# A change to a kernel

A Trainium2 kernel in raw Bass. Each change is traced through the code before it is run; then its result is given, and at the end why.

## The inputs

From the reference program:

~~~python
D_MODEL = 1024
BATCH = 1
SEQ = 128
DEPTH = 1
DEC_BATCH = 1
DEC_SEQ = 512
PAST_LEN = 128
GRID_W = 64
POS_BASE = 10000.0
N_DIR = 2
CONV_W = 4
LN_EPS = 1e-5
RMS_EPS = 1e-6
H_A = 4
DK_A = 128
DV_A = 128
QK_A = H_A * DK_A
W_A = H_A * DV_A
QKV_A = 2 * QK_A + W_A
CHUNK_A = 64
W_B = 512
NB_B = 4
BW_B = W_B // NB_B
LRU_C = 8.0
H_C = 4
DK_C = 128
DV_C = 128
QK_C = H_C * DK_C
W_C = H_C * DV_C
CHUNK_C = 64
N_GROUPS = 4
E_PER_GROUP = 8
N_EXPERTS = N_GROUPS * E_PER_GROUP
TOP_K = 2
D_EXPERT = 256
DN_ALPHA = (2 * DEPTH) ** 0.25
DN_BETA = (8 * DEPTH) ** -0.25
IN_SIZES = (QKV_A, W_B, W_A, N_DIR * H_A, N_DIR * H_A, W_B, QK_C, QK_C, W_C, W_C, N_DIR * H_C, N_DIR * H_C, 3 * D_MODEL)
N_IN = sum(IN_SIZES)
kernel_name = 'hybrid_bidir_deltanet_rglru_mlstm_hmoe_step'
~~~

The reference program's inputs, by name, type and shape:

~~~text
x_prompt: float32 [1, 128, 1024]
x_sample: float32 [1, 512, 1024]
state_delta: float32 [1, 1, 2, 4, 128, 128]
state_lru: float32 [1, 1, 2, 512]
state_mlstm_C: float32 [1, 1, 2, 4, 128, 128]
state_mlstm_n: float32 [1, 1, 2, 4, 128]
state_mlstm_m: float32 [1, 1, 2, 4]
c: float32 [1, 1024]
c_ctx: float32 [1024]
w_mod: float32 [1, 1024, 6144]
b_mod: float32 [1, 6144]
w_in: float32 [1, 1024, 8224]
conv_a: float32 [1, 4, 1536]
delta_a_log: float32 [1, 2, 4]
delta_dt_bias: float32 [1, 2, 4]
delta_norm: float32 [1, 128]
conv_b_w: float32 [1, 4, 512]
conv_b_b: float32 [1, 512]
lru_wa: float32 [1, 2, 4, 128, 128]
lru_ba: float32 [1, 2, 512]
lru_wx: float32 [1, 2, 4, 128, 128]
lru_bx: float32 [1, 2, 512]
lru_lambda: float32 [1, 2, 512]
mlstm_bi: float32 [1, 2, 4]
mlstm_bf: float32 [1, 2, 4]
mlstm_norm: float32 [1, 512]
w_pa: float32 [1, 512, 1024]
w_pb: float32 [1, 512, 1024]
w_pc: float32 [1, 512, 1024]
w_out: float32 [1, 1024, 1024]
ln1_g: float32 [1, 1024]
ln1_b: float32 [1, 1024]
ln2_g: float32 [1, 1024]
ln2_b: float32 [1, 1024]
w_rg: float32 [1, 1024, 4]
b_rg: float32 [1, 4]
w_re: float32 [1, 1024, 32]
b_re: float32 [1, 32]
w_e1: float32 [1, 32, 1024, 256]
w_e3: float32 [1, 32, 1024, 256]
w_e2: float32 [1, 32, 256, 1024]
~~~

## The kernel

This version passes the check below. Parts that the changes do not touch are left out, as marked.

~~~python
import math
import concourse.bass as bass
from concourse import mybir
F32 = mybir.dt.float32
I32 = mybir.dt.int32
ALU = mybir.AluOpType
ACT = mybir.ActivationFunctionType
AX = mybir.AxisListType.X
P = 128
D = 1024
KD = D // P
T_CTX, T_LAT = 128, 512
T = T_CTX + T_LAT
# ... lines 14 to 18 left out
NG, EPG = 4, 8
NE = NG * EPG
# ... lines 21 to 25 left out
C_ID, C_TRI, C_ONE, C_NEG, C_SU, C_IOTA, C_COL = 0, 128, 384, 512, 768, 896, 1536
C_TOK1, C_TOKP = C_COL + 8, C_COL + 16
C_SEL = C_COL + 24
N_CONST = C_COL + 32
# ... lines 30 to 36 left out
def tok(tt):
    return slice(tt * P, tt * P + P)
def ctok(tt):
    lo = 0 if tt == 0 else LAT + (tt - 1) * P
    return slice(lo, lo + P)
N_BLOCK = 10
N_MOD = 12
class Steps:
    def __init__(self, nc, name, labels):
        self.sem = nc.alloc_semaphore(name)
# ... lines 47 to 49 left out
    def step(self, *label):
        self.n += 1
        assert self.at[label] == self.n, (label, self.at[label], self.n)
        return self.sem
    def after(self, *label):
        return self.at[label]
# ... lines 56 to 60 left out
    def after(self, *label, turn):
        return (turn + 1) * self.count + self.at[label]
def program(nc, A, O, stop=99):
# ... lines 64 to 73 left out
    bank = [nc.alloc_psum_tensor(f"bank{i}", [P, 512], F32) for i in range(8)]
    def bc(ap, *shape):
        return ap.to_broadcast(list(shape))
    def heads(ap, n=HD):
        return ap.rearrange("p (h i) -> p h i", h=H)
    cst = sb("cst", [P, N_CONST])
# ... lines 80 to 92 left out
    ident = cst[:, C_ID:C_ID + P]
    tri = [cst[:, C_TRI + P * d:C_TRI + P * d + P] for d in range(2)]
    ones = cst[:, C_ONE:C_ONE + P]
    neg = [cst[:, C_NEG + P * d:C_NEG + P * d + P] for d in range(2)]
    col = lambda c: cst[:, c:c + 1]
    ring = sb("ring", [P, RING, 4096])
    landed = [nc.alloc_semaphore(f"block_landed{i}") for i in range(RING)]
    used = nc.alloc_semaphore("mod_half_used")
    stored = nc.alloc_semaphore("stored")
# ... lines 102 to 115 left out
    def mod_columns(pe, out, rows4):
        for j in range(4):
            mm = pe.matmul(out[:, 2 * j:2 * j + 2], rows4[:, P * j:P * j + P], cst[:, C_SEL:C_SEL + 2], start=True, stop=True)
        return mm
    base0 = cursor[0]
    x_sb = sb("x_sb", [P, NT, D])
    pos_r = sb("pos_r", [P, NT - 1, D // 2])
    pos_c = sb("pos_c", [P, D // 2])
# ... lines 124 to 135 left out
    got_cst = nc.alloc_semaphore("got_constants")
    got_lev = nc.alloc_semaphore("got_levels")
    got_x = [nc.alloc_semaphore(f"got_x{i}") for i in range(NT)]
    got_pos = nc.alloc_semaphore("got_pos")
    got_mod = [nc.alloc_semaphore(f"got_mod{i}") for i in range(4)]
    got_ws = nc.alloc_semaphore("got_w_small")
# ... lines 142 to 149 left out
    with nc.Block("ln1", no_gpsimd_drain=True) as block:
        @block.sync
        def _(sp):
            sp.dma_start(cond_in[:], A["cond"]).then_inc(got_cst, 16)
            sp.dma_start(vec[:], A["vecs"]).then_inc(got_cst, 16)
            sp.dma_start(cst[:, 0:P], A["consts"][:, 0:P]).then_inc(got_cst, 16)
            sp.dma_start(cst[:, C_COL:], A["consts"][:, C_COL:]).then_inc(got_cst, 16)
            for t in range(NT):
                sp.dma_start(x_sb[:, t, :], A["xs"][(t - 1) * P:t * P, :] if t else A["xp"]).then_inc(got_x[t], 16)
                if t == 0:
                    sp.dma_start(pos_c[:], A["pos"][0:P, D // 2:]).then_inc(got_pos, 16)
                    sp.dma_start(pos_r[:], A["pos"][:, 0:D // 2].rearrange("(t p) d -> p t d", p=P)).then_inc(got_pos, 16)
# ... lines 162 to 166 left out
            sp.dma_start(cst[:, P:C_COL], A["consts"][:, P:C_COL]).then_inc(got_lev, 16)
# ... lines 168 to 188 left out
        def _(dve):
# ... lines 190 to 194 left out
            for t in range(NT):
                dve.wait_ge(got_x[t], 16)
                if t:
                    if t == 1:
                        dve.wait_ge(got_pos, 32)
                    lo, hi = x_sb[:, t, 0:D // 2], x_sb[:, t, D // 2:]
# ... lines 201 to 213 left out
            for q in range(2):
                dve.wait_ge(ps.sem, ps.after("columns", 2 + q))
                for m in (q, 2 + q):
                    dve.scalar_tensor_tensor(modc[:, 4 * m:4 * m + 4, :], bank[7][:, 8 * m:8 * m + 8].rearrange("p (j c) -> p j c", c=2), 0.5,
                                             bc(vec[:, V_BMOD + 4 * m:V_BMOD + 4 * m + 4].unsqueeze(2), P, 4, 2),
# ... lines 219 to 290 left out
    got_half = nc.alloc_semaphore("got_mod_half")
    got_half2 = nc.alloc_semaphore("got_mod_half2")
    got_lru = nc.alloc_semaphore("got_w_lru")
# ... lines 294 to 339 left out
    with nc.Block("proj1", no_gpsimd_drain=True) as block:
# ... lines 341 to 505 left out
        def _(dve):
# ... lines 507 to 515 left out
            dve.tensor_tensor(spx[:, 0:40].rearrange("p (t s) -> p t s", s=8), smg[:, :, 8:16],
                              bc(row[:, R_DT:R_DT + 8].unsqueeze(1), P, NT, 8), ALU.add).then_inc(v1.step("sm", 1), 1)
            dve.tensor_tensor(spx[:, 40:80].rearrange("p (t s) -> p t s", s=8), smg[:, :, 24:32],
                              bc(row[:, R_BF:R_BF + 8].unsqueeze(1), P, NT, 8), ALU.add).then_inc(v1.step("sm", 2), 1)
            dve.tensor_tensor(smg[:, :, 16:24], smg[:, :, 16:24],
                              bc(row[:, R_BI:R_BI + 8].unsqueeze(1), P, NT, 8), ALU.add).then_inc(v1.step("sm", 3), 1)
# ... lines 522 to 528 left out
            dve.scalar_tensor_tensor(smg[:, :, 8:16], spx[:, 0:40].rearrange("p (t s) -> p t s", s=8), -1.0,
                                     bc(ea[:].unsqueeze(1), P, NT, 8), ALU.mult, ALU.mult).then_inc(v1.step("sm", 7), 1)
# ... lines 531 to 576 left out
            def scan(d, b):
# ... lines 578 to 585 left out
                for i, (lo, hi, init) in enumerate(((0, P, 0.0), (P, T, h0))):
                    sl = slice(lo, hi) if d == 0 else slice(hi - 1, lo - 1 if lo else None, -1)
# ... lines 588 to 599 left out
            def mod_column(m):
                dve.wait_ge(p1.sem, p1.after("columns", m))
                dve.scalar_tensor_tensor(modc[:, 4 * m:4 * m + 4, :], bank[7 if m < 9 else 6][:, 0:8].rearrange("p (m c) -> p m c", c=2), 0.5,
                                         bc(vec[:, V_BMOD + 4 * m:V_BMOD + 4 * m + 4].unsqueeze(2), P, 4, 2),
# ... lines 604 to 669 left out
    rows_sent = nc.alloc_semaphore("decay_rows_sent")
    got_g = [nc.alloc_semaphore(f"got_decay_rows{t}") for t in range(NT)]
    got_r = [nc.alloc_semaphore(f"got_decays_again{d}") for d in range(2)]
    got_s = nc.alloc_semaphore("got_delta_state")
    got_n = nc.alloc_semaphore("got_n_blocks")
    n_sent = nc.alloc_semaphore("n_blocks_sent")
    x_sent = nc.alloc_semaphore("x_blocks_sent")
    got_d = [nc.alloc_semaphore(f"got_inverse{b}") for b in range(2)]
    got_z, got_o = nc.alloc_semaphore("got_z_block"), nc.alloc_semaphore("got_o_block")
# ... lines 679 to 711 left out
    for g in range(NT):
        more = g + 1 < NT
        lp += pair("qk", g) + pair("u", g) + ([("f5", g + 1)] if more else []) + pair("kdu", g) + ([("x5", g + 1)] if more else []) + pair("o", g)
        lp += pair("dT", g + 1) + [("f6", g + 1)] + pair("ks", g + 1) + [("x6", g + 1)] if more else []
        la += pair("egb", g) + pair("qdec", g) + pair("u", g) + ([("f5", g + 1)] + pair("vb", g + 1) + pair("kd", g + 1)
                                                                 + pair("dT", g + 1) + [("f6", g + 1)] if more else [])
        lv += pair("B", g) + pair("qd", g) + pair("qkm", g) + sil("a", g) + pair("s", g) + ([("x5", g + 1)] if more else []) + sil("b", g) + pair("o", g)
        lv += (pair("w", g + 1) + [("x6", g + 1)] if more else []) + sil("c", g)
# ... lines 720 to 736 left out
    with nc.Block("delta", no_gpsimd_drain=True) as block:
        @block.sync
        def _(sp):
# ... lines 740 to 752 left out
            for t in range(NT):
# ... lines 754 to 756 left out
                for r in range(4):
                    b = slice(BS * r, BS * r + BS)
# ... lines 759 to 772 left out
            def load_inverse(g):
# ... lines 774 to 777 left out
                for d in range(2):
                    t = tile_of(g, d)
                    for r in range(4):
                        b = slice(BS * r, BS * r + BS)
                        src = (x_dram if d else xt_dram)[d, t].rearrange("h r i j -> r i h j")[r]
                        sp.dma_start(heads(dt_[g % 2][d][:])[b, :, b], src).then_inc(got_d[g % 2], 16)
                    for r in ((1, 3) if d else (0, 2)):
                        b = slice(BS * r, BS * r + BS)
# ... lines 786 to 808 left out
        def _(pe):
# ... lines 810 to 956 left out
            for g in range(NT):
                more = g + 1 < NT
# ... lines 959 to 971 left out
                if more:
# ... lines 973 to 984 left out
                if more:
# ... lines 986 to 992 left out
                if more:
# ... lines 994 to 1035 left out
        def _(act):
# ... lines 1037 to 1126 left out
            for g in range(NT):
                more = g + 1 < NT
# ... lines 1129 to 1139 left out
                if more:
                    fold("f5", g + 1)
                evac("b", g)
                if more:
                    weigh(g + 1)
                evac("c", g)
                if more:
# ... lines 1147 to 1182 left out
        def _(dve):
# ... lines 1184 to 1236 left out
            for i in range(1, BS - 1):
# ... lines 1238 to 1241 left out
                dve.tensor_tensor(t_, bc(xb[0:NB, :, i + 1:BS, i:i + 1], NB, 2, n, i), bc(xb[0:NB, :, i:i + 1, 0:i], NB, 2, n, i),
# ... lines 1243 to 1287 left out
            for g in range(NT):
                more = g + 1 < NT
# ... lines 1290 to 1316 left out
                if more:
# ... lines 1318 to 1329 left out
                if more:
# ... lines 1331 to 1336 left out
                dve.scalar_tensor_tensor(o_, o_, vec[:, V_DN:V_DN + 1], heads(orms[:, t, :]), ALU.mult, ALU.mult).then_inc(v3.step("on", t), 1)
                dve.wait_ge(v3.sem, v3.after("on", t))
# ... lines 1339 to 1357 left out
    w_out = nc.alloc_sbuf_tensor_at("w_out", [P, KD, D], F32, offset=stage2_keep)
    cursor[0] = max(cursor[0], stage2_keep + KD * D * 4)
# ... lines 1360 to 1376 left out
    rows = nc.alloc_sbuf_tensor_at("rows", [P, 4, 2, D], F32, offset=rows_off)
    mrd = nc.dram_tensor("mod_rows", (64, P), F32, kind="Internal").ap()
    got_c = nc.alloc_semaphore("got_mlstm_state")
    got_ab = [nc.alloc_semaphore(f"got_ab{i}") for i in range(3)]
    got_wc = [nc.alloc_semaphore(f"got_c{i}") for i in range(3)]
    got_wo = nc.alloc_semaphore("got_w_out")
    got_rows = nc.alloc_semaphore("got_mod_rows")
    mod_sent = nc.alloc_semaphore("mod_rows_sent")
# ... lines 1385 to 1398 left out
    p7 = Steps(nc, "merge_ab_tensor", [(x, i) for i in range(AB) for x in ("gate", "proj")])
    a7 = Steps(nc, "merge_ab_scalar", [("sg", i, x) for i in range(AB) for x in ("ctx", "lat")])
    v7 = Steps(nc, "merge_ab_vector", [x for i in range(AB) for x in [("ctx", i), ("lat", i)] + ([("sum", i)] if i % 2 else [])])
    p8c = Steps(nc, "merge_c_tensor", [("gate", 0)] + [x for j in range(KD) for x in ([("gate", j + 1)] if j + 1 < KD else []) + [("proj", j)]])
# ... lines 1403 to 1416 left out
    with nc.Block("mlstm", no_gpsimd_drain=True) as block:
# ... lines 1418 to 1467 left out
        def _(pe):
            def hd(t, h):
                return t[:, P * h:P * h + P]
            def gate(i):
# ... lines 1472 to 1480 left out
                mm.then_inc(p7.step("gate", i), 1)
# ... lines 1482 to 1497 left out
            for g in range(NT):
                for d in range(2):
# ... lines 1500 to 1503 left out
                    for h in range(H):
                        mm = pe.matmul(hd(qb(d), h), bc(aa[:, d, tile_of(g, d), h:h + 1], P, P), ident, start=True, stop=True)
# ... lines 1506 to 1515 left out
                gate(2 * g)
# ... lines 1517 to 1541 left out
                gate(2 * g + 1)
# ... lines 1543 to 1560 left out
            for i in range(LOOP, AB):
                gate(i)
# ... lines 1563 to 1569 left out
            def gate_c(j):
# ... lines 1571 to 1582 left out
                mm.then_inc(p8c.step("gate", j), 1)
# ... lines 1584 to 1599 left out
        def _(act):
            def squash(i):
                act.wait_ge(p7.sem, p7.after("gate", i))
# ... lines 1603 to 1606 left out
            for g in range(NT):
# ... lines 1608 to 1619 left out
                for d in range(2):
# ... lines 1621 to 1623 left out
                    for h in range(H):
                        hs = slice(P * h, P * h + P)
# ... lines 1626 to 1632 left out
            for j in range(KD):
                s_ = j % 2
                act.wait_ge(p8c.sem, p8c.after("gate", j))
# ... lines 1636 to 1642 left out
        def _(dve):
# ... lines 1644 to 1674 left out
            for g in range(NT):
                for d in range(2):
                    dve.wait_ge(p5.sem, p5.after("arow", g, d))
                    dve.tensor_reduce(s4(d, X_AMAX), heads(qb(d)[:, :]), AX, ALU.max).then_inc(v5.step("amax", g, d), 1)
                for d in range(2):
                    if g:
                        dve.wait_ge(p5.sem, p5.after("pt", g - 1, d))
                    dve.tensor_tensor(heads(am_[d][:]), heads(qb(d)[:, :]), bc(neg[d].unsqueeze(1), P, H, P),
                                      ALU.add).then_inc(v5.step("am", g, d), 1)
                for d in range(2):
                    dve.wait_ge(v5.sem, v5.after("am", g, d))
                    dve.tensor_reduce(s4(d, X_MLOC), heads(am_[d][:]), AX, ALU.max).then_inc(v5.step("mloc", g, d), 1)
# ... lines 1687 to 1704 left out
                for d in range(2):
                    dve.tensor_tensor(heads(am_[d][:]), heads(am_[d][:]), bc(s4(d, X_M).unsqueeze(2), P, H, P),
# ... lines 1707 to 1711 left out
                for d in range(2):
                    dve.wait_ge(v5.sem, v5.after("pm", g, d))
                    dve.tensor_reduce(s4(d, X_DEN), heads(am_[d][:]), AX, ALU.add).then_inc(v5.step("dsum", g, d), 1)
                product(2 * g)
                for d in range(2):
                    dve.wait_ge(p5.sem, p5.after("qc", g, d))
                    dve.wait_ge(a5.sem, a5.after("e", g, d))
                    dve.tensor_tensor(t1_[d][:, 0:3, 0:HD + 1], wide(d)[:, :, 0:HD + 1], bc(sm[d][:, E_WINT:E_WINT + 3].unsqueeze(2), P, 3, HD + 1), ALU.mult)
# ... lines 1720 to 1723 left out
                for d in range(2):
                    dve.tensor_tensor(c_[d][:, :, 0:HD + 1], c_[d][:, :, 0:HD + 1], bc(s4(d, E_SINT).unsqueeze(2), P, H, HD + 1),
# ... lines 1726 to 1752 left out
                for d in range(2):
# ... lines 1754 to 1757 left out
                    dve.tensor_tensor(value if again else heads(h_f[:, t, :]), value, bc(s4(d, X_DEN).unsqueeze(2), P, H, HD), ALU.mult).then_inc(v5.step("h", g, d), 1)
# ... lines 1759 to 1815 left out
    x1 = nc.alloc_sbuf_tensor_at("x1", [P, NT, D], F32, offset=yA_off)
    cursor[0] = stage5_keep
    pos2_r = sb("pos2_r", [P, NT - 1, D // 2])
    pos2_c = sb("pos2_c", [P, D // 2])
    lnr = sb("lnr", [P, 2, D])
    h2 = nc.alloc_sbuf_tensor_at("h2", [P, 3, D], F32, offset=base0 + 8 * CW * 4)
# ... lines 1822 to 1824 left out
    w_r = sb("w_r", [P, KD, NG + NE])
    h2d = nc.dram_tensor("h2_rows", (T, D), F32, kind="Internal").ap()
    yd = nc.dram_tensor("expert_rows", (2 * T, D), F32, kind="Internal").ap()
    got8 = nc.alloc_semaphore("got_ln_rows")
    got_x2 = nc.alloc_semaphore("got_x_again")
    sent8 = [nc.alloc_semaphore(f"h2_sent{i}") for i in range(3)]
    HS = 64
    W13, W2 = KD * 2 * DE, 2 * D
    mT1_off = stage1_keep + NT * H * HD * 4
    h2_end, low_off, smg_off = base0 + 8 * CW * 4 + 3 * D * 4, lev_off, hT_off - NT * 32 * 4
# ... lines 1835 to 1840 left out
    got_w1 = [[nc.alloc_semaphore(f"got_w1_{i}_{x}") for x in range(6)] for i in range(2)]
    got_w2 = [nc.alloc_semaphore(f"got_w2_{x}") for x in range(6)]
# ... lines 1843 to 1849 left out
    def filler(pe, n):
        for _ in range(n):
            pe.matmul(bank[7][:, 0:P], ident, ident, start=True, stop=True)
# ... lines 1853 to 1859 left out
    with nc.Block("out", no_gpsimd_drain=True) as block:
        @block.sync
        def _(sp):
            sp.dma_start(x1[:, 0, :], A["xp"]).then_inc(got_x2, 16)
            sp.dma_start(x1[:, 1:NT, :], A["xs"].rearrange("(t p) d -> p t d", p=P)).then_inc(got_x2, 16)
            sp.dma_start(pos2_c[:], A["pos"][0:P, D // 2:]).then_inc(got_x2, 16)
            sp.dma_start(pos2_r[:], A["pos"][:, 0:D // 2].rearrange("(t p) d -> p t d", p=P)).then_inc(got_x2, 16)
            sp.dma_start(lnr[:], A["ln"][0:2 * D].partition_broadcast(P).rearrange("p (a d) -> p a d", a=2)).then_inc(got8, 16)
# ... lines 1868 to 1880 left out
        def _(pe):
# ... lines 1882 to 1889 left out
            def logits(t):
                for k in range(KD):
                    if k % 4 == 0:
                        pe.wait_ge(a8.sem, a8.after(f"h{k // 4}", t))
                    mm = pe.matmul(bank[6][:, 64 * t:64 * t + NG + NE], hT[:, k, tok(t)], w_r[:, k, :], start=(k == 0), stop=(k == KD - 1))
# ... lines 1895 to 1904 left out
            for i in range(NT + 3):
# ... lines 1906 to 1909 left out
                if i == NT + 1:
                    filler(pe, 10)
# ... lines 1912 to 1915 left out
                if i == NT + 1:
                    filler(pe, 3)
# ... lines 1918 to 1932 left out
        def _(pool):
            pool.wait_ge(got_x2, 64)
            for t in range(1, NT):
                lo, hi = x1[:, t, 0:D // 2], x1[:, t, D // 2:]
# ... lines 1937 to 1939 left out
        def _(dve):
            half = lambda f: slice(512 * f, 512 * f + 512)
# ... lines 1942 to 1994 left out
    NSTAT, NXH = 6, 2 * T // HS
    NSORT = NE - NSTAT
# ... lines 1997 to 2000 left out
    NP = QS * Q_EXTRA // P
    NX = NXH // 2
    NU = NP + NX
    NJ = T // HS
    U_SORT = NSTAT // 2
    cursor[0] = route_base
    lgt = sb("lgt", [P, NT, NG + NE])
# ... lines 2008 to 2013 left out
    mk = sb("mk", [P, 2, NT, NE])
    mall = sb("mall", [P, NT, NE])
# ... lines 2016 to 2020 left out
    least = sb("least", [P, 2, NT, NU + 1])
    mku = sb("mku", [P, 2, NT, NU])
    rhs_off = cursor[0]
    rhs = sb("rhs", [P, 2, NT, 3, NU])
# ... lines 2025 to 2027 left out
    tmp = sb("tmp", [P, 2, NT, NE])
    tmp2 = nc.alloc_sbuf_tensor_at("tmp2", [P, NE, NJ], F32, offset=low_off + 5120)
    more = nc.alloc_sbuf_tensor_at("more", [P, 3, NE], F32, offset=low_off + 7456 + 8 * NU)
    vtmp = nc.alloc_sbuf_tensor_at("vtmp", [P, 3, 2 * NT, NE], F32, offset=tmp_off)
    whose = sb("whose", [P, NXH, NE])
    tab = nc.alloc_sbuf_tensor_at("tab", [P, 2, NU], F32, offset=low_off + 7456)
    lgt_off = route_base
    vals = nc.alloc_sbuf_tensor_at("vals", [P, 3, NE], F32, offset=lgt_off)
    srt = nc.alloc_sbuf_tensor_at("srt", [P, 8, NSORT], F32, offset=lgt_off + 384)
    assert cursor[0] <= route_base + 15008
    cursor[0] = low_off + 8192
    idx = sb("idx", [P, 2, NU], I32)
    gate = sb("gate", [P, NU])
    extra = sb("extra", [P, 1 + NXH], I32)
    order = sb("order", [P, NSORT], I32)
    ig = sb("ig", [P, 6, 1], I32)
    isc = sb("isc", [P, 6, 1], I32)
    gsc = sb("gsc", [P, 6, 1])
    assert cursor[0] <= hT_off
    xg = [nc.alloc_sbuf_tensor_at(f"xg{i}", [P, D], F32, offset=o) for i, o in enumerate((hT_off + 8192, ring_off + 6144))]
    zeroed = nc.alloc_semaphore("gather_zeroed")
    gathered = [nc.alloc_semaphore(f"gathered{i}") for i in range(2)]
    last_row = []
    TOP = [(0, [0]), (1, [0, 1]), (2, [1])]
    SOLO = [(3 + i, [R_TOP + i]) for i in range(R_SOLO - R_TOP)]
    PAIR = [(9 + i, [R_SOLO + 2 * i + h for h in range(2)]) for i in range(3)]
    QUAD = [(12 + i, [R_PAIR + 4 * i + h for h in range(4)]) for i in range(3)]
    TURNS = ([SOLO[0], QUAD[0], SOLO[1], SOLO[2], QUAD[1]] + TOP + [PAIR[0], SOLO[3], SOLO[4], PAIR[1], SOLO[5], QUAD[2], PAIR[2]])
    RANKS = []
    for _, ranks in TURNS:
        RANKS += [r for r in ranks if r not in RANKS]
    def unit_at(n):
        if n < U_SORT:
            return QS * Q_STAT // P + n
        return TURNS[n - U_SORT][0] if n < NP else n
    def loads_of(n):
        if n < U_SORT:
            return [2 * n, 2 * n + 1]
        if n < NP:
            return [NSTAT + RANKS.index(r) for r in TURNS[n - U_SORT][1]]
        return [NE + 2 * (n - NP) + h for h in range(2)]
    def user_of(load):
        return [n for n in range(NU) if load in loads_of(n)][-1]
    def new_loads(n):
        return [x for x in loads_of(n) if x not in loads_of(n - 1)]
    G_MAX, G_MIN, G_SUM, G_P, T_M1, T_M2, T_N1, T_N2, T_E, T_S, W_1, W_2, _ = range(13)
    lv9 = ["lgt", "gmax", "geq", "gv", "gmin", "goh", "lsel0", "lsel1", "m1", "eq1", "v1", "mn1", "oh1", "le2",
           "m2", "eq2", "v2", "mn2", "oh2", "ohs", "mall", "mk1", "mk2", "gsub", "dm", "gsum", "gp", "s", "r", "w1", "w2"]
# ... lines 2076 to 2082 stand in the diff
        @block.sync
        def _(sp):
            for h in range(2):
                load_second(sp, A["experts"][2 + h], 2 + h)
            for h in range(2):
                load_first(sp, A["experts"][4 + h], 4 + h)
            load_second(sp, A["experts"][4], 4)
            sp.wait_ge(v9.sem, v9.after("order"))
            load_second(sp, A["experts"][5], 5)
        @block.scalar
        def _(act):
            act.wait_ge(v9.sem, v9.after("gsub"))
            act.activation(w8[:, 0, :, 0:NG], w8[:, 0, :, 0:NG], ACT.Exp).then_inc(a9.step("gexp"), 1)
            act.wait_ge(v9.sem, v9.after("dm"))
            act.activation(w1s[:, T_E, :], w1s[:, T_E, :], ACT.Exp).then_inc(a9.step("dexp"), 1)
        @block.gpsimd
        def _(pool):
            last_row.extend([pool.to_reg(T - 1), pool.to_reg(2 * T - 1)])
            for x in range(2):
                pool.memset(xg[x][:], 0.0).then_inc(zeroed, 1)
            pool.wait_ge(zeroed, 2)
            for x in range(3):
                pool.wait_ge(sent8[x], 16 * len(range(x, NT, 3)))
            pool.wait_ge(v9.sem, v9.after("idx"))
            for x in range(2):
                pool.indirect_dma_start(xg[x][:], None, h2d, bass.IndirectOffsetOnAxis(idx[:, 0, unit_at(x):unit_at(x) + 1], 0),
# ... lines 2109 to 2115 stand in the diff
            for j in range(1, NT + 1):
                mm = pe.matmul(bank[0][:, NE * j:NE * NT + NE], ones, mall[:, 0:NT + 1 - j, :].rearrange("p t e -> p (t e)"),
                               start=False, stop=(j == NT), skip_group_check=True)
            mm.then_inc(p9.step("rank"), 1)
            filler(pe, 48)
            pe.wait_ge(v9.sem, v9.after("rhs2"))
            for n in range(2 * NT):
                pe.wait_ge(v9.sem, v9.after("oneh", n))
                mm = pe.matmul(bank[1][:, 0:3 * NU], oneh[:, n, :], rhs[:, n % 2, n // 2, :, :].rearrange("p a e -> p (a e)"),
                               start=(n == 0), stop=(n == 2 * NT - 1))
            mm.then_inc(p9.step("tab"), 1)
            filler(pe, 24)
        @block.vector
        def _(dve):
            s1 = lambda x: w1s[:, x, :]
            b_ = lambda ap, n: bc(ap.unsqueeze(2), P, NT, n)
            iota = lambda n: bc(cst[:, C_IOTA:C_IOTA + n].unsqueeze(1), P, NT, n)
            flat = lambda ap: ap.rearrange("p k t -> p (k t)")
            def done(name):
                dve.wait_ge(v9.sem, v9.after(name))
            dve.tensor_tensor(lgt[:], bank[6][:, 0:64 * NT].rearrange("p (t x) -> p t x", x=64)[:, :, 0:NG + NE],
                                  bc(row[:, R_BRG:R_BRG + NG + NE].unsqueeze(1), P, NT, NG + NE), ALU.add).then_inc(v9.step("lgt"), 1)
            done("lgt")
            lg, le = lgt[:, :, 0:NG], lgt[:, :, NG:].rearrange("p t (g e) -> p t g e", g=NG)
            def first_max(x, n, best, low, work, out, names):
                dve.tensor_reduce(s1(best), x, AX, ALU.max).then_inc(v9.step(names[0]), 1)
                done(names[0])
                dve.tensor_tensor(work, x, b_(s1(best), n), ALU.is_equal).then_inc(v9.step(names[1]), 1)
                done(names[1])
                dve.scalar_tensor_tensor(work, work, -64.0, iota(n), ALU.mult, ALU.add).then_inc(v9.step(names[2]), 1)
                done(names[2])
                dve.tensor_reduce(s1(low), work, AX, ALU.min).then_inc(v9.step(names[3]), 1)
                done(names[3])
                dve.tensor_tensor(out, work, b_(s1(low), n), ALU.is_equal).then_inc(v9.step(names[4]), 1)
                done(names[4])
            first_max(lg, NG, G_MAX, G_MIN, w8[:, 1, :, 0:NG], ohg[:], ("gmax", "geq", "gv", "gmin", "goh"))
            group = bc(ohg[:].unsqueeze(3), P, NT, NG, EPG)
            dve.tensor_tensor(lw[:], le, group, ALU.mult).then_inc(v9.step("lsel0"), 1)
            done("lsel0")
            dve.tensor_reduce(w8[:, 2, :, :], lw[:].rearrange("p t g e -> p t e g"), AX, ALU.add).then_inc(v9.step("lsel1"), 1)
            done("lsel1")
# ... lines 2157 to 2163 left out
            dve.tensor_tensor(by_group(mall[:]), group, bc(ohs[:].unsqueeze(2), P, NT, NG, EPG), ALU.mult).then_inc(v9.step("mall"), 1)
            for k in range(2):
                dve.tensor_tensor(by_group(mk[:, k, :, :]), group, bc(ohk[:, k, :, :].unsqueeze(2), P, NT, NG, EPG),
# ... lines 2167 to 2170 left out
            dve.tensor_reduce(s1(G_SUM), w8[:, 0, :, 0:NG], AX, ALU.add).then_inc(v9.step("gsum"), 1)
# ... lines 2172 to 2181 left out
            dve.tensor_scalar(vals[:, 0, 0:NSTAT], cst[:, C_IOTA:C_IOTA + NSTAT], 2.0, float(Q_STAT), ALU.mult, ALU.add).then_inc(v9.step("stat0"), 1)
            dve.memset(vals[:, 2, 0:NSTAT], float(HS // QS)).then_inc(v9.step("stat1"), 1)
            dve.wait_ge(p9.sem, p9.after("rank"))
            rank = bank[0][:, 0:NE * NT].rearrange("p (t e) -> p t e", e=NE)
            count = bank[0][:, NE * NT:NE * NT + NE]
            dve.tensor_tensor(tmp[:], mk[:], bc(rank.unsqueeze(1), P, 2, NT, NE), ALU.mult).then_inc(v9.step("rank"), 1)
            done("rank")
            dve.tensor_reduce(rk[:], tmp[:], AX, ALU.add).then_inc(v9.step("rank1"), 1)
            done("rank1")
            key, pos, few, wide, both_, room, twos = (srt[:, x, :] for x in range(7))
            some = slice(NSTAT, NE)
            dve.scalar_tensor_tensor(key, bank[0][:, NE * NT + NSTAT:NE * NT + NE], float(NE), cst[:, C_IOTA + NSTAT:C_IOTA + NE],
                                     ALU.mult, ALU.subtract).then_inc(v9.step("key"), 1)
            done("key")
            dve.tensor_tensor(ordm[:], bc(key.unsqueeze(1), P, NSORT, NSORT), bc(key.unsqueeze(2), P, NSORT, NSORT),
                              ALU.is_gt).then_inc(v9.step("ahead"), 1)
            done("ahead")
            dve.tensor_reduce(pos, ordm[:], AX, ALU.add).then_inc(v9.step("pos"), 1)
            done("pos")
            dve.tensor_scalar(few, pos, 2.0, 4.0, ALU.mult, ALU.min).then_inc(v9.step("top"), 1)
            dve.tensor_scalar(twos, pos, float(R_TOP), None, ALU.is_lt).then_inc(v9.step("two"), 1)
# ... lines 2203 to 2205 left out
            dve.scalar_tensor_tensor(room, pos, float(R_SOLO), twos, ALU.is_lt, ALU.add).then_inc(v9.step("room0"), 1)
            done("six")
            dve.scalar_tensor_tensor(both_, wide, 20.0, pos, ALU.min, ALU.add).then_inc(v9.step("four"), 1)
            dve.tensor_scalar(few, pos, float(R_PAIR), 1.0, ALU.is_lt, ALU.add).then_inc(v9.step("room1"), 1)
# ... lines 2210 to 2214 left out
            dve.scalar_tensor_tensor(more[:, 2, :], vals[:, 2, :], -float(QS), count, ALU.mult, ALU.add).then_inc(v9.step("left"), 1)
            done("left")
            dve.scalar_tensor_tensor(tmp2[:], bc(cst[:, C_IOTA:C_IOTA + NJ].unsqueeze(1), P, NE, NJ), float(HS), bc(more[:, 2, :].unsqueeze(2), P, NE, NJ),
                                     ALU.mult, ALU.is_lt).then_inc(v9.step("more0"), 1)
            done("more0")
            dve.tensor_reduce(more[:, 0, :], tmp2[:], AX, ALU.add).then_inc(v9.step("more"), 1)
            done("more")
            dve.tensor_tensor_scan(more[:, 1, :], ones[:, 0:NE], more[:, 0, :], 0.0, ALU.mult, ALU.add).then_inc(v9.step("upto"), 1)
            done("upto")
            dve.tensor_tensor(more[:, 2, :], more[:, 1, :], more[:, 0, :], ALU.subtract).then_inc(v9.step("before"), 1)
            done("before")
            dve.scalar_tensor_tensor(more[:, 2, :], more[:, 2, :], float(HS // QS), vals[:, 2, :], ALU.mult, ALU.subtract).then_inc(v9.step("behind"), 1)
            done("behind")
            dve.scalar_tensor_tensor(vals[:, 1, :], more[:, 2, :], float(Q_EXTRA), vals[:, 0, :], ALU.add, ALU.subtract).then_inc(v9.step("jump"), 1)
            done("jump")
            dve.tensor_tensor(vtmp[:], bc(mk[:].rearrange("p k t e -> p (k t) e").unsqueeze(1), P, 3, 2 * NT, NE),
                              bc(vals[:].unsqueeze(2), P, 3, 2 * NT, NE), ALU.mult).then_inc(v9.step("off"), 1)
            done("off")
            dve.tensor_reduce(hj[:], vtmp[:], AX, ALU.add).then_inc(v9.step("off1"), 1)
            done("off1")
            dve.scalar_tensor_tensor(flat(beyond[:]), hj[:, 2, :], float(QS), flat(rk[:]), ALU.mult, ALU.is_le).then_inc(v9.step("q"), 1)
            done("q")
            dve.tensor_tensor(flat(beyond[:]), flat(beyond[:]), hj[:, 1, :], ALU.mult).then_inc(v9.step("w"), 1)
            done("w")
            dve.tensor_tensor(flat(slot[:]), flat(beyond[:]), hj[:, 0, :], ALU.add).then_inc(v9.step("u"), 1)
            done("u")
            dve.scalar_tensor_tensor(slot[:], slot[:], float(QS), rk[:], ALU.mult, ALU.add).then_inc(v9.step("slot"), 1)
            done("slot")
            pairs = lambda ap: ap.rearrange("p k t e -> p (k t) e")
            dve.scalar_tensor_tensor(pairs(least[:]), bc(cst[:, C_IOTA:C_IOTA + NU + 1].unsqueeze(1), P, 2 * NT, NU + 1), float(P),
                                     bc(flat(slot[:]).unsqueeze(2), P, 2 * NT, NU + 1), ALU.mult, ALU.is_le).then_inc(v9.step("least"), 1)
            done("least")
            dve.tensor_reduce(flat(place[:]), pairs(least[:])[:, :, 1:NU + 1], AX, ALU.add).then_inc(v9.step("unit"), 1)
            done("unit")
            dve.scalar_tensor_tensor(place[:], place[:], -float(P), slot[:], ALU.mult, ALU.add).then_inc(v9.step("place"), 1)
            dve.tensor_tensor(mku[:], least[:, :, :, 0:NU], least[:, :, :, 1:NU + 1], ALU.subtract).then_inc(v9.step("mku"), 1)
            done("mku")
            first = cst[:, C_TOK1:C_TOK1 + NT].unsqueeze(1)
            both = cst[:, C_TOK1:C_TOK1 + 16].rearrange("p (k t) -> p k t", k=2)[:, :, 0:NT]
            dve.tensor_tensor(rhs[:, :, :, 0, :], mku[:], bc(first.unsqueeze(3), P, 2, NT, NU), ALU.mult).then_inc(v9.step("rhs0"), 1)
            dve.tensor_tensor(rhs[:, :, :, 1, :], mku[:], bc(both.unsqueeze(3), P, 2, NT, NU), ALU.mult).then_inc(v9.step("rhs1"), 1)
            dve.scalar_tensor_tensor(rhs[:, :, :, 2, :], mku[:], 0.5, bc(w1s[:, W_1:W_1 + 2, :].unsqueeze(3), P, 2, NT, NU), ALU.mult,
                                     ALU.mult).then_inc(v9.step("rhs2"), 1)
# ... lines 2258 to 2270 stand in the diff
            done("tab")
            dve.scalar_tensor_tensor(idx[:], slots, -1.0, tab[:], ALU.add, ALU.add).then_inc(v9.step("idx"), 1)
            dve.tensor_scalar(gate[:], bank[1][:, 2 * NU:3 * NU], 1.0, None, ALU.mult).then_inc(v9.step("gate"), 1)
            dve.tensor_tensor(ordm[:], bc(pos.unsqueeze(1), P, NSORT, NSORT), bc(cst[:, C_IOTA:C_IOTA + NSORT].unsqueeze(2), P, NSORT, NSORT),
                              ALU.is_equal).then_inc(v9.step("ord0"), 1)
            done("ord0")
            dve.tensor_tensor(ordm[:], ordm[:], bc(cst[:, C_IOTA + NSTAT:C_IOTA + NE].unsqueeze(1), P, NSORT, NSORT),
                              ALU.mult).then_inc(v9.step("ord1"), 1)
            done("ord1")
# ... lines 2280 to 2285 stand in the diff
    yo = [nc.alloc_sbuf_tensor_at(f"yo{i}", [P, D], F32, offset=o) for i, o in enumerate((route_base + 8192, rows_off + 40960))]
    uh = nc.alloc_sbuf_tensor_at("uh", [P, 2, DE], F32, offset=ring_off + 18432)
    hidT = nc.alloc_sbuf_tensor_at("hidT", [P, 2, 2 * P], F32, offset=route_base + 12288)
    scattered = [nc.alloc_semaphore(f"scattered{i}") for i in range(2)]
    EXPERT = lambda n: A["experts"][bass.ds(n, 1)].rearrange("a p n -> (a p) n")
    class Marks:
        def __init__(self, name, labels):
            self.sem = {x: nc.alloc_semaphore(f"{name}_{x}") for x in labels}
    pt_m = Marks("te", ("xT", "hT", "f1a", "f1", "f2"))
    ac_m = Marks("se", ("x", "tanh", "h", "y"))
    ve_m = Marks("ve", ("x", "u", "hid", "y"))
    po_m = Marks("pe", ("small", "rows"))
    on = lambda units, n: units > 2 * (n - NP)
    in2 = lambda n: 16 * (n // 2 + 1)
    def sync_units(sp):
        def first_half(expert, x, i):
            sp.wait_ge(pt_m.sem[("f1a", "f1")[i]], user_of(x - 6) + 1)
            load_half(sp, EXPERT(expert), x % 6, i)
        def first_halves(expert, x):
            for i in range(2):
                first_half(expert, x, i)
        def expert_of(x):
            r = RANKS[x - NSTAT]
            return sp.value_load(order[0:1, r:r + 1], min_val=0, max_val=NE - 1)
        def second(expert, x):
            sp.wait_ge(pt_m.sem["f2"], user_of(x - 6) + 1)
            load_second(sp, EXPERT(expert), x % 6)
        def sorted_loads(load, n):
            for x in new_loads(n):
                if x > NSTAT + 1 or load is second:
                    load(expert_of(x), x)
        def extra_loads(load, n):
            u = 2 * (n - NP)
            for h, x in enumerate(loads_of(n)):
                with sp.If(units > u + h):
                    load(sp.value_load(extra[0:1, 1 + u + h:2 + u + h], min_val=0, max_val=NE - 1), x)
        for i in range(2):
            for x in (NSTAT, NSTAT + 1):
                first_half(expert_of(x), x, i)
        for n in range(U_SORT, NP):
            sorted_loads(first_halves, n)
            if n > U_SORT:
                sorted_loads(second, n - 1)
        units = sp.value_load(extra[0:1, 0:1], min_val=0, max_val=NXH)
        extra_loads(first_halves, NP)
        sorted_loads(second, NP - 1)
        def rest(n):
            with sp.If(on(units, n)):
                if n + 1 < NU:
                    extra_loads(first_halves, n + 1)
                extra_loads(second, n)
                if n + 1 < NU:
# ... lines 2338 to 2340 left out
    def pool_units(pool):
        def prepare(n):
# ... lines 2343 to 2346 left out
            if n >= 2:
                pool.tensor_copy(ig[:, n % 6, :], idx[:, 0, unit_at(n):unit_at(n) + 1])
            pool.tensor_copy(gsc[:, n % 6, :], gate[:, unit_at(n):unit_at(n) + 1]).then_inc(po_m.sem["small"], 1)
# ... lines 2350 to 2353 left out
        def scatter(n):
            if n >= 2:
                pool.wait_ge(scattered[n % 2], in2(n - 2))
            pool.tensor_copy(isc[:, n % 6, :], idx[:, 1, unit_at(n):unit_at(n) + 1]).then_inc(po_m.sem["rows"], 1)
# ... lines 2358 to 2360 left out
            pool.indirect_dma_start(yd, bass.IndirectOffsetOnAxis(isc[:, n % 6, :], 0), yo[n % 2][:], None,
# ... lines 2362 to 2367 left out
        units = pool.value_load(extra[0:1, 0:1], min_val=0, max_val=NXH)
# ... lines 2369 to 2375 left out
        def rest(n):
            with pool.If(on(units, n)):
                if n + 4 < NU:
# ... lines 2379 to 2383 left out
                if n + 1 < NU:
# ... lines 2385 to 2387 left out
    def pe_units(pe):
# ... lines 2389 to 2403 left out
        def ready(got, each, n, h):
            x = loads_of(n)[h]
            pe.wait_ge(got[x % 6], each * (x // 6 + 1))
# ... lines 2407 to 2411 left out
        def parts(n):
            w = P // len(loads_of(n))
            return [(slice(w * h, w * h + w), x % 6) for h, x in enumerate(loads_of(n))]
# ... lines 2415 to 2429 left out
        def ffn2(n, halves=4):
# ... lines 2431 to 2436 left out
            for f in range(2):
                for k in range(2):
                    for hs, w in parts(n):
                        at = D * k + 512 * f
# ... lines 2441 to 2451 left out
        units = pe.value_load(extra[0:1, 0:1], min_val=0, max_val=NXH)
        def xT_if(n):
            if n < NU:
# ... lines 2455 to 2457 left out
        def ffn1_if(n):
            if n < NU:
# ... lines 2460 to 2473 left out
        def rest(n):
            with pe.If(on(units, n)):
# ... lines 2476 to 2482 left out
                if n + 1 < NU:
# ... lines 2484 to 2486 left out
    def act_units(act):
# ... lines 2488 to 2515 left out
        units = act.value_load(extra[0:1, 0:1], min_val=0, max_val=NXH)
        def x_if(n):
            if n < NU:
# ... lines 2519 to 2521 left out
        def tanh_if(n):
            if n < NU:
# ... lines 2524 to 2534 left out
        def rest(n):
            with act.If(on(units, n)):
# ... lines 2537 to 2540 left out
                if n + 1 < NU:
# ... lines 2542 to 2544 left out
    def dve_units(dve):
# ... lines 2546 to 2557 left out
        def y_(n):
# ... lines 2559 to 2561 left out
            dve.tensor_copy(yo[n % 2][:, 512:D], bank[6][:, :]).then_inc(ve_m.sem["y"], 1)
# ... lines 2563 to 2569 left out
        units = dve.value_load(extra[0:1, 0:1], min_val=0, max_val=NXH)
        def x_if(n):
            if n < NU:
                with dve.If(on(units, n)):
                    x_(n)
                    dve.nop()
        def hid_if(n):
            if n < NU:
                with dve.If(on(units, n)):
                    hid_(n)
                    dve.nop()
        hid_(NP - 1)
        x_if(NP)
        y_(NP - 2)
        hid_if(NP)
        x_if(NP + 1)
        y_(NP - 1)
        def rest(n):
            with dve.If(on(units, n)):
                hid_if(n + 1)
                x_if(n + 2)
                y_(n)
                if n + 1 < NU:
                    rest(n + 1)
                dve.nop()
        rest(NP)
    with nc.Block("experts", no_gpsimd_drain=True) as block:
        @block.sync
        def _(sp):
            sync_units(sp)
        @block.gpsimd
        def _(pool):
            pool_units(pool)
        @block.tensor
        def _(pe):
            pe_units(pe)
        @block.scalar
        def _(act):
            act_units(act)
        @block.vector
        def _(dve):
            dve_units(dve)
    if stop <= 10:
        return dict(locals())
    cursor[0] = rows_off + 2 * D * 4
    yt = sb("yt", [P, NT, 2, D])
# ... lines 2616 to 2621 stand in the diff
    got_l2 = nc.alloc_semaphore("got_ln2_rows")
    v11 = Steps(nc, "final_vector", turns8(NT + 1, (0, ("g0", "g1", "res", "mv")), (1, ("rec", "gain", "out"))))
    a11 = Steps(nc, "final_scalar", [(x, t) for t in range(NT) for x in ("square", "sqrt")])
    p11 = Steps(nc, "final_tensor", [("sum", t) for t in range(NT)])
    with nc.Block("final", no_gpsimd_drain=True) as block:
# ... lines 2627 to 2633 stand in the diff
                sp.wait_ge(v11.sem, v11.after("out", t))
                sp.dma_start(O["y"][t * P:t * P + P, :], x1[:, t, :]).then_inc(out_sent, 16)
# ... lines 2636 to 2646 stand in the diff
        @block.scalar
        def _(act):
            for t in range(NT):
                act.wait_ge(v11.sem, v11.after("mv", t))
                act.activation(yt[:, t, 1, :], x1[:, t, :], ACT.Square, bias=mv11[:, t, 0:1], accum_out=mv11[:, t, 1:2]).then_inc(
                    a11.step("square", t), 1)
                act.wait_ge(a11.sem, a11.after("square", t))
                act.activation(rs11[:, t:t + 1], mv11[:, t, 1:2], ACT.Sqrt, bias=col(E_LN), scale=1.0 / D).then_inc(a11.step("sqrt", t), 1)
        @block.vector
        def _(dve):
            def residual(t):
                dve.wait_ge(p11.sem, p11.after("sum", t))
                for f in range(2):
                    fs = slice(512 * f, 512 * f + 512)
                    dve.tensor_tensor(yt[:, t, 0, fs], bank[2 * (t % 4) + f][:, :], rows[:, 0, 1 if t else 0, fs],
                                      ALU.mult).then_inc(v11.step(f"g{f}", t), 1)
                dve.wait_ge(v11.sem, v11.after("g1", t))
                dve.scalar_tensor_tensor(x1[:, t, :], x1[:, t, :], ALPHA, yt[:, t, 0, :], ALU.mult, ALU.add,
                                         accum_out=st11[:, t:t + 1]).then_inc(v11.step("res", t), 1)
                dve.wait_ge(v11.sem, v11.after("res", t))
                dve.tensor_scalar(mv11[:, t, 0:1], st11[:, t:t + 1], -1.0 / D, None, ALU.mult).then_inc(v11.step("mv", t), 1)
            def norm(t):
                dve.wait_ge(a11.sem, a11.after("sqrt", t))
                dve.reciprocal(rs11[:, t:t + 1], rs11[:, t:t + 1]).then_inc(v11.step("rec", t), 1)
                dve.scalar_tensor_tensor(x1[:, t, :], x1[:, t, :], mv11[:, t, 0:1], lnr2[:, 0, :], ALU.add,
                                         ALU.mult).then_inc(v11.step("gain", t), 1)
                dve.wait_ge(v11.sem, v11.after("gain", t))
                dve.scalar_tensor_tensor(x1[:, t, :], x1[:, t, :], rs11[:, t:t + 1], lnr2[:, 1, :], ALU.mult,
                                         ALU.add).then_inc(v11.step("out", t), 1)
            for i in range(NT + 1):
                if i < NT:
                    residual(i)
                if i == 1:
                    dve.wait_ge(got_l2, 16)
                if i:
                    norm(i - 1)
    return dict(locals())
def host_layout(i):
    import numpy as np
    f = {k: np.asarray(v) for k, v in i.items()}
    out = {}
# ... lines 2688 to 2711 left out
    for b, name in enumerate(("w_pa", "w_pb", "w_pc")):
        gate = w_in[:, 5152 + D * b:5152 + D * (b + 1)].reshape(KD, P, KD, P)
        merge[:, :, b, 0:KD] = gate.transpose(2, 1, 0, 3)
        merge[:, :, b, KD:] = f[name][0].reshape(4, P, KD, P).transpose(2, 1, 0, 3)
    out["merge"] = merge.reshape(KD, P, -1)
    out["w_out"] = np.ascontiguousarray(f["w_out"][0].reshape(KD, P, D).transpose(1, 0, 2))
    out["w_r"] = np.ascontiguousarray(np.concatenate([f["w_rg"][0], f["w_re"][0]], axis=1).reshape(KD, P, NG + NE).transpose(1, 0, 2))
    out["ln"] = np.concatenate([f[n].reshape(-1) for n in ("ln1_g", "ln1_b", "ln2_g", "ln2_b")])
    experts = np.empty((NE, P, KD * 2 * DE + 2 * D), w_in.dtype)
    first = experts[:, :, :KD * 2 * DE].reshape(NE, P, KD, 2, DE)
    for b, name in enumerate(("w_e1", "w_e3")):
        first[:, :, :, b] = f[name][0].reshape(NE, KD, P, DE).transpose(0, 2, 1, 3)
    experts[:, :, KD * 2 * DE:].reshape(NE, P, 2, D)[:] = f["w_e2"][0].reshape(NE, 2, P, D).transpose(0, 2, 1, 3)
# ... lines 2725 to 2727 left out
def shape_constants():
# ... lines 2729 to 2738 left out
    c[:, C_IOTA:C_IOTA + NT * P] = np.arange(NT * P)
# ... lines 2740 to 2744 left out
    freqs = np.exp(-math.log(10000.0) * np.arange(D // 4, dtype=np.float32) / (D // 4)).astype(np.float32)
# ... lines 2746 to 2749 left out
OUTPUTS = {"lru": (P, 8), "delta": (2, P, H * HD), "mc": (2, P, H * HD), "mn": (2, P, H), "mm": (8,), "y": (T, D)}
# ... lines 2751 to 2768 left out
~~~

## The check

Each version is built for the chip and then run in the instruction-level simulator with its race detector on. The run must end, and the outputs must be finite and agree with the reference within bounds. A version can fail by a data race, a semaphore race, a deadlock, NaN or inf, wrong values, a read of memory that it has not written, or a refusal by the build. The simulator fills memory that was never written with NaN and refuses most reads of bytes that still belong to an earlier tile.

## Change 1, to the kernel above

~~~diff
--- before.py
+++ after.py
@@ -2076,7 +2076,7 @@
     lv9 += ["stat0", "stat1", "rank", "rank1", "key", "ahead", "pos", "top", "two", "six", "room0", "four", "room1", "base", "room", "left",
             "more0", "more", "upto", "before", "behind", "jump", "off", "off1", "q", "w", "u", "slot"]
     lv9 += ["least", "unit", "place", "mku", "rhs0", "rhs1", "rhs2"] + [("oneh", n) for n in range(2 * NT)]
-    lv9 += ["whose", "whose1", "extra", "n_extra", "tab", "idx", "gate", "ord0", "ord1", "ord2", "order"]
+    lv9 += ["tab", "idx", "gate", "ord0", "ord1", "ord2", "order", "whose", "whose1", "extra", "n_extra"]
     v9 = Steps(nc, "route_vector", [x if isinstance(x, tuple) else (x,) for x in lv9])
     a9, p9 = Steps(nc, "route_scalar", [("gexp",), ("dexp",)]), Steps(nc, "route_tensor", [("rank",), ("tab",)])
     with nc.Block("route", no_gpsimd_drain=True) as block:
@@ -2109,7 +2109,7 @@
                                         bounds_check=last_row[0], oob_is_err=False).then_inc(gathered[x], 16)
         @block.tensor
         def _(pe):
-            filler(pe, 22)
+            filler(pe, 14)
             pe.wait_ge(v9.sem, v9.after("mall"))
             pe.matmul(bank[0][:, 0:NE * NT], cst[:, C_SU:C_SU + P], mall[:].rearrange("p t e -> p (t e)"),
                       start=True, stop=False, skip_group_check=True)
@@ -2258,13 +2258,6 @@
             for n in range(2 * NT):
                 dve.tensor_scalar(oneh[:, n, :], cst[:, C_IOTA:C_IOTA + P], place[:, n % 2, n // 2:n // 2 + 1], None,
                                   ALU.is_equal).then_inc(v9.step("oneh", n), 1)
-            sums = bc(more[:, 1, :].unsqueeze(1), P, NXH, NE)
-            dve.tensor_tensor(whose[:], sums, bc(cst[:, C_IOTA:C_IOTA + NXH].unsqueeze(2), P, NXH, NE), ALU.is_le).then_inc(v9.step("whose"), 1)
-            done("whose")
-            dve.tensor_reduce(tmp2[:, 0:NXH, 0], whose[:], AX, ALU.add).then_inc(v9.step("whose1"), 1)
-            done("whose1")
-            dve.tensor_scalar(extra[:, 1:1 + NXH], tmp2[:, 0:NXH, 0], float(NE - 1), None, ALU.min).then_inc(v9.step("extra"), 1)
-            dve.tensor_scalar(extra[:, 0:1], more[:, 1, NE - 1:NE], 1.0, None, ALU.mult).then_inc(v9.step("n_extra"), 1)
             dve.wait_ge(p9.sem, p9.after("tab"))
             slots = bank[1][:, 0:2 * NU].rearrange("p (a e) -> p a e", a=2)
             dve.tensor_scalar(tab[:], slots, 1.0, 65536.0, ALU.is_lt, ALU.mult).then_inc(v9.step("tab"), 1)
@@ -2280,6 +2273,13 @@
             dve.tensor_reduce(key, ordm[:], AX, ALU.add).then_inc(v9.step("ord2"), 1)
             done("ord2")
             dve.tensor_scalar(order[:], key, 1.0, None, ALU.mult).then_inc(v9.step("order"), 1)
+            sums = bc(more[:, 1, :].unsqueeze(1), P, NXH, NE)
+            dve.tensor_tensor(whose[:], sums, bc(cst[:, C_IOTA:C_IOTA + NXH].unsqueeze(2), P, NXH, NE), ALU.is_le).then_inc(v9.step("whose"), 1)
+            done("whose")
+            dve.tensor_reduce(tmp2[:, 0:NXH, 0], whose[:], AX, ALU.add).then_inc(v9.step("whose1"), 1)
+            done("whose1")
+            dve.tensor_scalar(extra[:, 1:1 + NXH], tmp2[:, 0:NXH, 0], float(NE - 1), None, ALU.min).then_inc(v9.step("extra"), 1)
+            dve.tensor_scalar(extra[:, 0:1], more[:, 1, NE - 1:NE], 1.0, None, ALU.mult).then_inc(v9.step("n_extra"), 1)
     if stop <= 9:
         return dict(locals())
     xgT = nc.alloc_sbuf_tensor_at("xgT", [P, 2, KD, P], F32, offset=route_base)
@@ -2616,6 +2616,7 @@
     st11 = sb("st11", [P, NT])
     mv11 = sb("mv11", [P, NT, 2])
     rs11 = sb("rs11", [P, NT])
+    got_y0 = nc.alloc_semaphore("got_first_columns")
     got_y = [nc.alloc_semaphore(f"got_y{i}") for i in range(NT)]
     out_sent = nc.alloc_semaphore("out_sent")
     lnr2 = nc.alloc_sbuf_tensor_at("lnr2", [P, 2, D], F32, offset=stage2_keep)
@@ -2627,7 +2628,8 @@
         @block.sync
         def _(sp):
             for t in range(NT):
-                sp.dma_start(yt[:, t, :, :], yd.rearrange("(k r) d -> r k d", k=2)[t * P:t * P + P]).then_inc(got_y[t], 16)
+                for cs, got in [(slice(0, 512), got_y0), (slice(512, D), got_y[0])] if t == 0 else [(slice(0, D), got_y[t])]:
+                    sp.dma_start(yt[:, t, :, cs], yd.rearrange("(k r) d -> r k d", k=2)[t * P:t * P + P, :, cs]).then_inc(got, 16)
                 if t == 1:
                     sp.dma_start(lnr2[:], A["ln"][2 * D:4 * D].partition_broadcast(P).rearrange("p (a d) -> p a d", a=2)).then_inc(got_l2, 16)
             for t in range(NT):
@@ -2636,11 +2638,12 @@
             sp.wait_ge(out_sent, 16 * NT)
         @block.tensor
         def _(pe):
+            filler(pe, 30)
             for t in range(NT):
-                pe.wait_ge(got_y[t], 16)
                 if t >= 4:
                     pe.wait_ge(v11.sem, v11.after("g1", t - 4))
                 for f in range(2):
+                    pe.wait_ge(got_y0 if t == 0 and f == 0 else got_y[t], 16)
                     for k in range(2):
                         mm = pe.matmul(bank[2 * (t % 4) + f][:, :], ident, yt[:, t, k, 512 * f:512 * f + 512], start=(k == 0), stop=(k == 1))
                 mm.then_inc(p11.step("sum", t), 1)
~~~

### Trace

1. Hunks, in order.
- H1: `lv9` moves "whose", "whose1", "extra", "n_extra" behind "order"; this changes the `v9` counts.
- H2: route `filler(pe, 22)` becomes 14 (`bank[7]`).
- H3/H4: the four DVE instructions move to the end of the route block (`whose`, `tmp2`, `more`, `extra`).
- H5: new semaphore `got_y0`.
- H6: the load of `yt[:, 0]` is split into two column halves, on `got_y0` and `got_y[0]`.
- H7: `filler(pe, 30)` is added in "final" (`bank[7]`, `ident`); the PE wait moves into the `f` loop.

2. Do the labels match the code? `step` asserts `self.at[label] == self.n`. After the `oneh` steps the code issues tab, idx, gate, ord0, ord1, ord2, order, whose, whose1, extra, n_extra. The list has the same order. With B the count after the last `oneh`, tab drops from B+5 to B+1, idx to B+2, order to B+7, and whose rises to B+8. All waits go through `after`, so they follow.

3. Does a waiter lose `extra`? Pool waits for "idx" and then reads `idx`, `h2d` and writes `xg`. SP waits for "order" and then issues `load_second(sp, A["experts"][5], 5)`. Neither names `extra`. Every printed `value_load(extra...)` is in the "experts" block, after the block boundary that also carries `gate` and `order` to Pool.

4. Does `load_second(..., 5)` now overwrite live route scratch? Before the change, "order" was the last DVE step, so that DMA came after all DVE route work. It is now unordered with four instructions. They touch:
- `whose`: allocated from `route_base` after `tmp`;
- `tmp2`: `low_off + 5120`, 32 × NJ × 4 bytes;
- `more`: `low_off + 7456 + 8 * NU`;
- `extra`: above `low_off + 8192`.

The destination of slot 5 is defined in lines 1835 to 1840, which are left out. The purpose of the wait hints that slot 5 overlays scratch used as late as "order". The "ord" steps use `ordm`, `srt` and `order`. `order` and `extra` must survive into "experts", so slot 5 avoids them. `route_base` becomes `xgT` (8192 bytes), `yo[0]` at +8192 and `hidT` at +12288 during "experts", while slot 5 holds weights. `yo[0]` is 4096 bytes and `hidT` 2048, so bytes 0 to 14336 of the route area belong to other live tensors. `whose` lies below `route_base + 15008`. A second-layer weight of `W2 = 2 * D` floats is 8192 bytes and cannot start inside that span. `tmp2` and `more` at `low_off` are not placed against slot 5 by any printed line. This is an open risk, not a finding.

5. What are the same-engine neighbours after the move? The waits `done("whose")` and `done("whose1")` travel with the block.
- `whose` reads `more[:, 1, :]`, written at "upto" and waited on with `done("upto")`.
- `whose1` writes `tmp2[:, 0:NXH, 0]`, last read at "more", which has `done("more")`.
- `tab` starts at 7456 and covers 2 × NU × 4 = 8·NU bytes, ending exactly where `more` begins. The earlier write of `tab` therefore leaves `more` intact.
- `tmp2` ends at 5120 + 128·NJ. With NJ = 640/64 = 10 that is 6400, below 7456.
- `ordm` is allocated in left-out lines. If it overlapped `whose`, `done("ord2")` still precedes the write.

Removing the waits from the earlier position affects `tab`. It waits for p9 "tab", and PE reaches that only after all ten `oneh` steps, so everything earlier on DVE is covered.

6. The shorter filler in H2 only changes timing; `pe.wait_ge(... "mall")` still follows it.

7. Split DMA. The source is [128, 2, 512], with 2048-byte contiguous rows, and the destination `yt[:, 0, :, cs]` has the same shape. Each half has its own semaphore, which reaches 16 once. The Trainium skill, "DMA: Bandwidth & Descriptors", warns that only the full 16 means the data has landed, and that with two DMAs in flight on one semaphore a wait for 16 can pass before the first has landed; here each half has its own semaphore and is waited for at the full 16. One more semaphore is small against the 256 on the core, of which some are reserved; the total cannot be formed from the printed lines.

8. PE trips in "final".
- t=0, f=0 waits for `got_y0` ≥ 16 and reads columns 0:512 into bank 0.
- t=0, f=1 waits for `got_y[0]` and reads 512:1024 into bank 1.
- t=2 uses banks 4 and 5; t=3 uses banks 6 and 7.
- t=4 waits for "g1" of tile 0, then `got_y[4]`, and writes banks 0 and 1.

DVE writes `yt[:, 0, 0, fs]` only after "sum" 0, which follows both waits. ACT writes `yt[:, 0, 1, :]` after "mv".

9. Does the new filler collide in `bank[7]`? It writes columns 0:128 at block entry. DVE reads bank 7 only in `residual(3)`, after "sum" 3. The Trainium skill, "PSUM — Partial Sum Buffer", states that matmuls start and complete in program order, so the filler finishes first. The k=0 matmul has `start=True` over all 512 columns and overwrites the filler's data. Earlier use of bank 7 ends at the block boundary, and `ident` is long loaded.

10. Weighing. No printed line shows a fault. The riskiest access in the split load, the f=1 read of tile 0, is closed by `pe.wait_ge(got_y0 if t == 0 and f == 0 else got_y[t], 16)`. The remaining exposure is the slot 5 load against `tmp2` and `more`, whose address is unseen; an overlap would be a data race. The forecast is a pass.

Verdict before the run: it passes the check (chance of passing: 77 in 100).

### Result

The version failed with a data race.

~~~text
RaceCondition: Single-core race (core 0)
WRITE(ew2_5_5935) without proper synchronization with prior op READ(more_6445) which is DVE instruction #1164, but this WRITE is only synchronized with DVE instructions through #1163. The current op is SDMA packets on HWDGE queue of SP (qSPDynamicHW) engines 0,1,2,3,4,5,6,7,8,9,10,11,12,13,14,15 (#226 on engine 0).
Prior Instruction I-6752 : DVE TensorTensor out=[dt.float32@whose_6447_set:[[640, 128], [1, 640]]] in=[dt.float32@more_6445_set+32:[[96, 128], [0, 20], [1, 32]], dt.float32@cst_49_set+896:[[1568, 128], [1, 20], [0, 32]]] op=AluOpType.is_le  update:S[route_vector]++1
Current Instruction I-6470 :  SP DMACopy wait:S[route_vector]>=83 out=[dt.float32@ew2_5_5935_set:[[2048, 128], [1, 2048]]] in=[dt.float32@in_experts_set+3936256:[[6144, 128], [1, 2048]]] queue=qSPDynamicHW mode=Copy oob_is_err=True cce_op=AluOpType.bypass single_packet=False ant_dge_precooked=True  update:S[got_w2_5]+=16
~~~

## Trying a fix

Step 4 named this overlap as an open risk: `ew2_5` overwrites `more` while "whose", count 84, reads it, because SP waits only for 83, "order". H1 and H4 put four steps behind that count. SP must wait for the last, "n_extra", 87, which also covers the `tmp2` accesses.

~~~diff
--- before.py
+++ after.py
@@ -2088,5 +2088,5 @@
                 load_first(sp, A["experts"][4 + h], 4 + h)
             load_second(sp, A["experts"][4], 4)
-            sp.wait_ge(v9.sem, v9.after("order"))
+            sp.wait_ge(v9.sem, v9.after("n_extra"))
             load_second(sp, A["experts"][5], 5)
         @block.scalar
~~~

Count 87 is reached only after the last DVE route step, so the slot 5 load follows every access to `more` and `tmp2`, as before the change. DVE waits for nothing that this load supplies, so no deadlock arises. Pool still starts at "idx". The remaining risks are a left-out address of `ordm` overlapping `more`, now that "ord0" comes first, and a hidden fault in the split load; both look unlikely. Chance of passing: 91 in 100.

The patched version passed the check.

The run confirms that waiting for "n_extra" orders the slot 5 load and that the moved order gives right values, in the simulator only; the patched version was not run on a chip. This cures the fault: the last read of `more` is in the "n_extra" step, so the wait is no later than needed. It gives up the overlap of this load with the four moved instructions. The split load and both filler edits were not tested alone. That `tmp2` lies under `ew2_5` is still likely, not shown.

## Why change 1 failed

The rule comes from the code and the message: a load may start only when each compute access to the scratch that it overlays is complete; here the accesses in question are on DVE. In the passing kernel "order" was the last of the 87 `v9` steps, so a wait for it covered them all. A chip is exposed too (not run): the Trainium skill, "Trainium Architecture — The Big Picture", calls unsynchronised access to the same memory a real hazard.

The trace in hindsight. Step 4 found the right pair and step 10 discounted it. Step 4 read the wait as guarding what the "ord" steps use (`ordm`, `srt`, `order`), although it had noted that "order" was the last DVE step, so the wait guarded all route scratch.

The printed code pointed at the overlap. The small tensors `idx`, `gate`, `extra` and `order`, which the "experts" block reads, start at `cursor[0] = low_off + 8192`, and `W2 = 2 * D` floats is 8192 bytes. `tmp2` (at +5120), `tab` (at +7456) and `more` (just behind `tab`) are placed by hand in the upper part of that gap. Step 4 held both numbers and tested the size only against `route_base`. That made an overlay at `low_off` likely, so a data race outweighed a pass. The counts in steps 2 and 5 are correct.

Step 3 has the block boundary carry `order` to Pool. In the printed lines the reader of `order` is SP, in `expert_of`; this has no part in the failure.

To carry over. When instructions move past the step that another engine waits on before a DMA, list every buffer they touch and compare those offsets with the size of the DMA's destination. If the step used to be the engine's last one, treat the wait as guarding all scratch that this engine uses in the block, until the addresses show otherwise.
